# A change to a kernel

A Trainium2 kernel in raw Bass. Each change is traced through the code before it is run; then its result is given, and at the end why.

## The inputs

From the reference program:

~~~python
D_MODEL = 1024
BATCH = 1
SEQ = 2048
DEPTH = 1
D_MIX = D_MODEL
D_REC = D_MIX // 2
D_ATT = D_MIX - D_REC
N_LRU_BLOCKS = 8
LRU_BLOCK = D_REC // N_LRU_BLOCKS
LRU_C = 8.0
CONV_WIDTH = 4
HEAD_DIM = 64
N_HEADS = D_ATT // HEAD_DIM
DILATED_PATTERNS = ((128, 1), (512, 4), (2048, 16))
ROPE_THETA = 10000.0
NORM_EPS = 1e-6
NEG_INF = -1e30
D_IN_PROJ = 2 * D_REC + 4 * D_ATT
SPLIT_IDX = (D_REC, 2 * D_REC, 2 * D_REC + D_ATT, 2 * D_REC + 2 * D_ATT, 2 * D_REC + 3 * D_ATT)
DEPTH_2 = 2
GRID_W = 64
CTX_LEN = 256
BRANCH = 256
MIX_WIDTH = 4 * BRANCH
CONV_K = 3
ATT_HEADS = 4
ATT_KV_HEADS = 2
Q_BLOCK = 128
HG_HEADS = 4
HG_DK = BRANCH // HG_HEADS
HG_DV = BRANCH // HG_HEADS
HG_CHUNK = 64
FN_GROUPS = 4
FN_DIM = BRANCH // FN_GROUPS
EPS = 1e-6
IN_SPLITS = (256, 256, 256, 256,
             256, 128, 128, 256,
             256, 256, 256, 256, 256,
             256, 256)
IN_COLS = 3584
_drawn_inputs = setup_inputs
def setup_inputs(seed=0):
    out = dict(first_inputs(seed))
    for name, value in second_inputs(seed + 1).items():
        if name != "x":
            out[name + "_2"] = value
    return out
def setup_inputs(seed=0):
    import zlib
    import numpy as np
    out = dict(_drawn_inputs(seed))
    spreads = {}
    factors = {'conv_b': 3.954,
     'b_rg_a': 30.417,
     'b_rg_x': 8.0,
     'ctx_2': 8.0,
     'c_ctx_2': 8.0,
     'b_mod_2': 2.754,
     'q_norm_g_2': 8.0,
     'k_norm_g_2': 8.0,
     'hgrn_lb_2': 6.21,
     'hgrn_norm_g_2': 4.027}
    for name, (base, spread) in spreads.items():
        noise = np.random.default_rng([zlib.crc32(name.encode()), seed]).standard_normal(out[name].shape)
        drawn = base * np.exp(spread * noise) if base else spread * noise
        out[name] = __import__('jax').numpy.asarray(drawn.astype(out[name].dtype))
    for name, factor in factors.items():
        out[name] = (out[name] * factor).astype(out[name].dtype)
    return out
~~~

## The kernel

This version passes the check below. Parts that the changes do not touch are left out, as marked.

~~~python
from contextlib import ExitStack, contextmanager
import numpy as np
import concourse.bass as bass
from concourse import mybir
F32 = mybir.dt.float32
F32R = mybir.dt.float32r
I32 = mybir.dt.int32
ALU = mybir.AluOpType
ACT = mybir.ActivationFunctionType
AXX = mybir.AxisListType.X
P = 128
D = 1024
S = 2048
KT = D // P
NT = S // P
CH = 512
GC = 256
# ... lines 18 to 22 left out
HD = 64
# ... lines 24 to 28 left out
        self.h, self.base = handle, 0
    def at(self, n):
        return self.base + n
class Env:
    def __init__(self, nc, A):
        self.nc, self.A = nc, A
# ... lines 35 to 41 left out
    def sem(self, name):
        if name not in self.sems:
            if self.free:
                self.sems[name] = self.free.pop()
            else:
                self.made += 1
                self.sems[name] = Sem(self.stack.enter_context(self.nc.semaphore(f"{name}_{self.made}")))
        return self.sems[name]
# ... lines 50 to 53 left out
        before = set(self.sems)
        yield
        self.retire(*sorted(n for n in self.sems if n not in before and n not in LASTING))
    def sb(self, ctx, name, shape, dt=F32):
        self.n_names += 1
        return ctx.enter_context(self.nc.sbuf_tensor(f"{name}_{self.n_names}", shape, dt))
# ... lines 60 to 62 left out
    def banks(self, ctx, name, n):
        self.n_names += 1
        return [ctx.enter_context(self.nc.psum_tensor(f"{name}{i}_{self.n_names}", [P, CH], F32)) for i in range(n)]
    def load_groups(self, eng, upto):
        for g in range(self.loaded, min(upto, len(self.groups))):
            if g >= 2:
                eng.wait_ge(self.sem("w_used").h, g - 1)
            ap, c0 = self.groups[g]
            eng.dma_start(self.wring[:, g % 2, :, :],
                          ap[:, c0:c0 + GC].rearrange("(k p) c -> p k c", p=P)).then_inc(self.sem(f"w_loaded{g % 2}").h, 16)
        self.loaded = max(self.loaded, min(upto, len(self.groups)))
    def group_here(self, eng, g):
        eng.wait_ge(self.sem(f"w_loaded{g % 2}").h, 16 * (g // 2 + 1))
        return self.wring[:, g % 2, :, :]
class Link:
    def __init__(self, eng, sem):
        self.eng, self.sem, self.n = eng, sem, 0
    def __call__(self, ins):
        self.n += 1
        ins.then_inc(self.sem.h, 1)
# ... lines 83 to 89 stand in the diff
        ("norm_g_2", A["norm_g_2"], 16), ("conv_b", A["conv_b"], 4), ("b_rg_a", A["b_rg_a"], 4), ("b_rg_x", A["b_rg_x"], 4),
        ("lru_lambda", A["lru_lambda"], 4), ("conv_w", A["conv_w"], 16), ("norm_rec", A["norm_rec"], 4),
        ("norm_att", A["norm_att"], 4), ("b_ada", A["b_ada"], 24),
        ("b_mod_2", A["b_mod_2"], 48), ("conv_w_2", A["conv_w_2"], 12), ("hgrn_lb_2", A["hgrn_lb_2"], 8),
        ("hgrn_norm_g_2", A["hgrn_norm_g_2"], 4),
    ]
    place, tile, at = {}, 0, 0
    for name, _, n in rows:
        if at + n > P:
            tile, at = tile + 1, 0
        place[name] = (tile, at)
        at += n
    used = [max((p[1] + n) for (name, _, n), p in ((r, place[r[0]]) for r in rows) if p[0] == t) for t in range(tile + 1)]
# ... lines 103 to 110 stand in the diff
        ang = env.sb(ctx, "angle", [P, NT, 32])
        nn = env.sb(ctx, "turns", [P, NT, 32])
# ... lines 113 to 142 stand in the diff
            dve.memset(env.mhalf[:, :], -0.5)
            dve.memset(env.ones[:, :], 1.0).then_inc(env.sem("ones_set").h, 1)
            dve.wait_ge(ld.h, n_ld)
            dve.tensor_copy(env.levmask[:, :, :, :], levm[:, :, :, :])
            dve.tensor_copy(posf[:, :], posi[:, :]).then_inc(env.sem("pos_float").h, 1)
            dve.wait_ge(tr.h, 1)
            for t in range(nt):
                ins = dve.tensor_copy(env.vcols[:, t, 0:used[t]], ps[:, t * P:t * P + used[t]])
            ins.then_inc(ev.h, 1)
            dve.memset(env.eps[:, :], EPS)
            dve.wait_ge(ev.h, 1)
# ... lines 154 to 160 stand in the diff
            link(dve.tensor_scalar(nn[:, :, :], nn[:, :, :], -MAGIC, None, ALU.add))
            for part in TWO_PI_PARTS:
                link(dve.scalar_tensor_tensor(out=ang[:, :, :], in0=nn[:, :, :], scalar=-part, in1=ang[:, :, :],
# ... lines 164 to 169 left out
            for half in range(2):
                dve.tensor_copy(env.cosF[:, :, half, :], t1[:, :, :])
# ... lines 172 to 175 left out
            lam = env.cols("lru_lambda", 4)
# ... lines 177 to 182 left out
                link(dve.tensor_tensor(acc, acc, z2, ALU.mult))
                link(dve.tensor_scalar(acc, acc, 1.0 / n, None, ALU.add))
            link(dve.tensor_tensor(acc, acc, z, ALU.mult))
# ... lines 186 to 197 stand in the diff
            act.activation(env.sp[:, 0, :], env.sp[:, 4, :], ACT.Exp, scale=-1.0).then_inc(env.sem("lam_exp").h, 1)
            act.wait_ge(env.sem("lb_diff").h, 1)
            act.activation(env.lb[:, 0, :, :], env.lb[:, 2, :, :], ACT.Sigmoid).then_inc(env.sem("lb_done").h, 1)
            act.activation(env.lb[:, 1, :, :], env.lb[:, 2, :, :], ACT.Sigmoid, scale=-1.0).then_inc(env.sem("lb_done").h, 1)
# ... lines 202 to 275 stand in the diff
        for q in range(0, n, 4):
# ... lines 277 to 290 stand in the diff
        block = ctx.enter_context(nc.Block())
# ... lines 292 to 297 stand in the diff
            env.load_groups(sp, env.next_group + 2)
        @block.scalar
        def _(act):
            def evac(gi):
                g0, m, col, mod = groups[gi]
                for j in range(4):
                    k = 2 * j
                    act.wait_ge(tb.h, tb.at(8 * gi + k + 1))
                    act.activation(hT[:, k, col:col + m * P], ps[0][j % 2][:, 0:m * P], ACT.Identity,
                                   bias=mod[1][:, k:k + 1], scale=mod[0][:, k:k + 1]).then_inc(ev[0].h, 1)
            for i in range(len(tiles)):
                act.wait_ge(xl[i % RX].h, xl[i % RX].at(16 * (i // RX + 1)))
                if i >= 2:
                    act.wait_ge(sq.h, sq.at(i - 1))
                act.activation(junk[:, i % 2, :], x[:, i % RX, :], ACT.Square, accum_out=st[:, 0, i:i + 1]).then_inc(sq.h, 1)
# ... lines 313 to 316 left out
        def _(pool):
            for i in range(len(tiles)):
                pool.wait_ge(ms.h, ms.at(i + 1))
                pool.tensor_tensor(st[:, 2, i:i + 1], st[:, 1, i:i + 1], env.mhalf[:, :], ALU.pow).then_inc(rs.h, 1)
        @block.vector
        def _(dve):
            def evac(gi):
                g0, m, col, mod = groups[gi]
                for j in range(4):
                    k = 2 * j + 1
                    dve.wait_ge(tb.h, tb.at(8 * gi + k + 1))
                    dve.tensor_scalar(hT[:, k, col:col + m * P], ps[1][j % 2][:, 0:m * P], mod[0][:, k:k + 1],
                                      mod[1][:, k:k + 1], ALU.mult, ALU.add).then_inc(ev[1].h, 1)
            def mean(i):
                dve.wait_ge(sq.h, sq.at(i + 1))
                dve.tensor_scalar(st[:, 1, i:i + 1], st[:, 0, i:i + 1], 1.0 / D, EPS, ALU.mult, ALU.add).then_inc(ms.h, 1)
            mean(0)
            for i in range(len(tiles)):
# ... lines 335 to 337 left out
                dve.tensor_scalar(x[:, i % RX, :], x[:, i % RX, :], st[:, 2, i:i + 1], None, ALU.mult).then_inc(xn.h, 1)
# ... lines 339 to 345 left out
        def _(pe):
            for gi, (g0, m, col, mod) in enumerate(groups):
                pe.wait_ge(xn.h, xn.at(g0 + m))
                for k in range(KT):
                    n = 4 * gi + k // 2
                    if n >= 2:
                        pe.wait_ge(ev[k % 2].h, ev[k % 2].at(n - 1))
                    for j in range(m):
                        mm = pe.transpose(ps[k % 2][n % 2][:, j * P:(j + 1) * P],
                                          x[:, (g0 + j) % RX, k * P:(k + 1) * P], env.ident[:, :])
                    mm.then_inc(tb.h, 1)
# ... lines 357 to 361 left out
def stage_recurrent(env, hT, yaT, sumsq):
    nc, A = env.nc, env.A
# ... lines 364 to 369 left out
    with ExitStack() as ctx:
# ... lines 371 to 383 left out
        block = ctx.enter_context(nc.Block())
        @block.sync
        def _(sp):
            sp.wait_ge(env.sem("wg_zero").h, 1)
            for g, name in enumerate(("w_rg_a", "w_rg_x")):
                for b in range(8):
                    r = HD * (b % 2)
                    sp.dma_start(wg[r:r + HD, g, b // 2, r:r + HD], A[name][0, b, :, :]).then_inc(env.sem("wg_loaded").h, 16)
            env.load_groups(sp, g0 + 6)
# ... lines 393 to 437 left out
        def _(act):
            def take_x(c, q):
# ... lines 440 to 443 left out
                act.activation(xp[:, 3 + q * CH:3 + (q + 1) * CH], psx[n % 2][:, :], ACT.Copy).then_inc(xe.h, 1)
            def take_g(c, q):
# ... lines 446 to 449 left out
                act.activation(gs[:, c % 2, q * CH:(q + 1) * CH], psg[n % 2][:, :], ACT.Silu).then_inc(ge.h, 1)
# ... lines 451 to 453 left out
            for c in range(CT):
                if c >= 1:
                    act.wait_ge(ss.h, ss.at(c))
                for g, (dst, key) in enumerate(((rr, "b_rg_a"), (ii, "b_rg_x"))):
                    for q in range(NCH):
                        n = (2 * c + g) * NCH + q
                        act.wait_ge(gm.h, gm.at(n + 1))
                        act.activation(dst[:, q * CH:(q + 1) * CH], psr[n % 2][:, :], ACT.Sigmoid,
                                       bias=env.cols(key, 4)[:, c:c + 1]).then_inc(sg.h, 1)
# ... lines 463 to 478 left out
        def _(pool):
            pool.memset(wg[:, :, :, :], 0.0).then_inc(env.sem("wg_zero").h, 1)
            for c in range(CT):
                pool.wait_ge(sg.h, sg.at((2 * c + 2) * NCH))
                pool.wait_ge(cv.h, cv.at(c + 1))
                pool.tensor_tensor(ii[:, :], ii[:, :], xc[:, :], ALU.mult).then_inc(ix.h, 1)
        @block.vector
        def _(dve):
            link = Link(dve, env.sem("dve_chain"))
# ... lines 488 to 523 left out
def stage_qkvg(env, hT, QT, KTt, v_d, gb_d):
# ... lines 525 to 532 left out
    with ExitStack() as ctx:
# ... lines 534 to 537 left out
        ps = env.banks(ctx, "ps_proj", 4)
        pt = env.banks(ctx, "ps_qk", 2)
        block = ctx.enter_context(nc.Block())
        @block.sync
        def _(sp):
            env.load_groups(sp, g0 + 8)
            for i in range(NRO):
                sp.wait_ge(dv[i].h, dv[i].at(16 * (4 * NT // NRO)))
        @block.tensor
        def _(pe):
            def turn(b):
                st_n = 4 * (b + 1)
                pe.wait_ge(st.h, st.at(st_n))
                for pr in range(2):
                    n = 2 * b + pr
                    if n >= 2:
                        pe.wait_ge(tc.h, tc.at(n - 1))
                    for j in range(4):
                        mm = pe.transpose(pt[n % 2][:, j * P:(j + 1) * P], nat[:, (4 * b + j) % NRN, pr * P:(pr + 1) * P],
                                          env.ident[:, :])
                    mm.then_inc(tq.h, 1)
# ... lines 559 to 579 left out
        def _(act):
            def copy_turned(b):
                for pr in range(2):
# ... lines 583 to 586 left out
                    act.activation(dst, pt[n % 2][:, :], ACT.Copy, scale=-(HD ** -0.5) if g < 2 else 1.0).then_inc(tc.h, 1)
# ... lines 588 to 592 left out
            for u in range(4 * NT):
# ... lines 594 to 596 left out
                act.activation(vb[:, u % NRO, :], ps[u % 4][:, 0:GC], ACT.Copy if u < 2 * NT else ACT.Silu).then_inc(av.h, 1)
# ... lines 598 to 620 left out
        def _(pool):
            for r in range(4 * NT):
                pool.wait_ge(rd.h, rd.at(r + 1))
                if r >= NRN:
                    pool.wait_ge(tq.h, tq.at(2 * ((r - NRN) // 4) + 2))
                pool.tensor_tensor(nat[:, r % NRN, :], ta[:, r % 2, :], tb[:, r % 2, :], ALU.add).then_inc(st.h, 1)
# ... lines 627 to 631 left out
def stage_dilated(env, vspace, QT, KTt, v_d, res_d, mod_d):
# ... lines 633 to 655 left out
    with ExitStack() as ctx:
        V = vspace[:, :, :].rearrange("p (b x) s -> p b (x s)", b=2).rearrange("p b (t c) -> p b t c", c=H1 * HD)
        sc = env.sb(ctx, "scores", [P, 2, 4, 2 * P])
        pr = sc
# ... lines 660 to 666 left out
        ps = env.banks(ctx, "ps_score", 4)
        pt = env.banks(ctx, "ps_pt", 2)
        pv = env.banks(ctx, "ps_pv", 2)
        block = ctx.enter_context(nc.Block())
        @block.sync
        def _(sp):
# ... lines 673 to 699 left out
            for u in range(1, U, 2):
# ... lines 701 to 707 left out
                rows = res_d[p][q0:q0 + dil * (P - 1) + 1:dil, :]
# ... lines 709 to 716 left out
        def _(pe):
# ... lines 718 to 728 left out
            def turn(u):
                w = plan[u][5]
                pe.wait_ge(ex.h, ex.at(4 * (u + 1)))
                for b in range(2):
                    if u >= 1:
                        c = (tc0, tc1)[b]
                        pe.wait_ge(c.h, c.at(u))
                    for j in range(2):
                        for x in range(w):
                            mm = pe.transpose(pt[b][:, (j * w + x) * P:(j * w + x + 1) * P],
                                              pr[:, u % 2, 2 * b + j, x * P:(x + 1) * P], env.ident[:, :])
                    mm.then_inc(tm.h, 1)
# ... lines 741 to 779 left out
        def _(dve):
# ... lines 781 to 799 left out
            def keep(u):
# ... lines 801 to 803 left out
                row, got = mrow[:, y % 2, :], pv[u % 2][:, GC:2 * GC]
# ... lines 805 to 853 left out
def stage_output1(env, yaT, sumsq, res_d, gb_d, gate, h_d, gate_d, mod_d):
    nc, A = env.nc, env.A
# ... lines 856 to 859 left out
    ld = [env.sem(f"o_rows{i}") for i in range(NB)]
# ... lines 861 to 869 left out
    with ExitStack() as ctx:
# ... lines 871 to 894 left out
        block = ctx.enter_context(nc.Block())
        quad = lambda t: t.rearrange("p (a b) -> p a b", b=P)
        @block.sync
        def _(sp):
            def load_rows(t):
                if t >= NB:
                    sp.wait_ge(yb.h, yb.at(t - NB + 1))
                rows = slice(t * P, (t + 1) * P)
# ... lines 903 to 932 left out
        def _(pool):
# ... lines 934 to 937 left out
            for t in range(NT + 2):
                if t < NT:
# ... lines 940 to 944 left out
                    R = r[:, t % NB, :, :]
# ... lines 946 to 958 left out
        def _(pe):
            def turn(t):
                pe.wait_ge(yb.h, yb.at(t + 1))
                if t >= 1:
                    pe.wait_ge(tcl.h, tcl.at(t))
                for j in range(4):
                    mm = pe.transpose(pT[:, j * P:(j + 1) * P], ybn[:, t % 2, j * P:(j + 1) * P], env.ident[:, :])
                mm.then_inc(tm.h, 1)
            def part(v, x, banks, hi, lo, done):
                for half in range(2):
                    cols = slice(half * CH, (half + 1) * CH)
# ... lines 970 to 1052 left out
        def _(dve):
            link = Link(dve, env.sem("dve_chain"))
            def weigh(t):
# ... lines 1056 to 1067 left out
                for p in range(3):
                    rows = R[:, p, 0:o].rearrange("p (h e) -> p h e", e=HD)
                    ins = dve.tensor_tensor(rows, rows, s[:, 7 + p, :, None].to_broadcast([P, H1, HD]), ALU.mult)
                ins.then_inc(rm.h, 1)
            def modulation():
# ... lines 1073 to 1079 left out
                for l in range(2):
                    gain = env.vcols[:, gt, go + 8 * l:go + 8 * l + 8]
                    for v in range(2):
                        mods = env.mods[f"l{l}"]
# ... lines 1084 to 1095 left out
            for t in range(NT + 2):
                if 1 <= t < NT:
                    weigh(t)
                if t >= 2:
# ... lines 1100 to 1103 left out
                    for half in range(2):
                        sl = slice(half * CH, (half + 1) * CH)
# ... lines 1106 to 1133 left out
CTX = 256
W = S + CTX
WT = W // P
CHUNKS = [(q * CH, CH) for q in range(S // CH)] + [(S, CTX)]
class Split:
    def __init__(self, env, ctx, hT, jobs, KS, NB):
        self.KS, self.NB = KS, NB
        self.env, self.hT, self.jobs, self.g0 = env, hT, jobs, env.next_group
# ... lines 1142 to 1146 left out
        self.ps = env.banks(ctx, "ps_proj", 8)
# ... lines 1148 to 1152 left out
        self.first = [min(x for x, (g, _) in enumerate(self.chunks) if g == gg) * (KT // KS) for gg in range(len(jobs))]
# ... lines 1154 to 1160 left out
        env, KS, NB = self.env, self.KS, self.NB
# ... lines 1162 to 1184 left out
        env, KS, NB = self.env, self.KS, self.NB
# ... lines 1186 to 1211 left out
        env, KS, NB = self.env, self.KS, self.NB
# ... lines 1213 to 1243 left out
    def close(self):
        n, g = len(self.steps), len(self.jobs)
        for s_, c_ in ((self.fhs, n), (self.fls, n), (self.whs, 2 * g), (self.wls, 2 * g), (self.stp, n)):
            s_.base += c_
        for e, s_ in self.out.items():
            s_.base += sum(1 for gg, _ in self.chunks if self.jobs[gg][2] == e)
        self.env.next_group += g
# ... lines 1251 to 1254 left out
        block = ctx.enter_context(nc.Block())
# ... lines 1256 to 1264 left out
        def _(sp):
            env.load_groups(sp, proj.g0 + 3 + 1)
        @block.tensor
        def _(pe):
            proj.tensor(pe)
        @block.scalar
        def _(act):
            proj.scalar(act, take)
        @block.vector
        def _(dve):
            proj.vector(dve, None)
# ... lines 1276 to 1278 left out
def stage_hgrn_scan(env, layer, d, hT, qT, vN, oT, out_ctx):
    nc, A = env.nc, env.A
# ... lines 1281 to 1292 left out
    with ExitStack() as ctx:
# ... lines 1294 to 1306 left out
        block = ctx.enter_context(nc.Block())
# ... lines 1308 to 1310 left out
        def slots():
# ... lines 1312 to 1317 left out
        def _(sp):
            env.load_groups(sp, g + 1 + 1)
        @block.tensor
        def _(pe):
# ... lines 1322 to 1354 left out
            def turn(s, pr):
                n = steps[s][1]
                pe.wait_ge(up[pr].h, up[pr].at(ups(s + 1)))
                if s + 1 < NSTEP:
                    pe.wait_ge(sg[pr].h, sg[pr].at(2 * s + 4))
                for i in range(n):
                    mm = pe.transpose(pf[pr][:, i * P:(i + 1) * P], kb[:, s % 2, pr, i * P:(i + 1) * P], env.ident[:, :])
                mm.then_inc(tm[pr].h, 1)
# ... lines 1363 to 1411 left out
        def _(act):
# ... lines 1413 to 1420 left out
            def keep(s, pr, ph):
# ... lines 1422 to 1424 left out
                for h in range(2):
                    for b in range(P // (2 * x)):
                        rows = slice(2 * x * b + x * kh, 2 * x * b + x * kh + x)
# ... lines 1428 to 1478 left out
        def _(dve):
# ... lines 1480 to 1496 left out
            def keep(s, pr, ph):
                n = steps[s][1]
                x = 1 << max(ph - 1, 0)
                half = kh if ph == 0 else qh
# ... lines 1501 to 1551 left out
    for pr in range(2):
# ... lines 1553 to 1558 left out
def stage_hgrn_norm(env, layer, oT, zT, chunks):
    nc = env.nc
    units = [(pr, c) for pr in range(2) for c in chunks]
    sq, mm_, rt, rc, sd, yo = (env.sem(n) for n in ("o_squared", "o_mean", "o_root", "o_recip", "o_scaled", "o_gated"))
    with ExitStack() as ctx:
        o2 = env.sb(ctx, "o_sq", [P, 2, CH])
        rr = env.sb(ctx, "o_rms", [P, 2, CH])
        ps = env.banks(ctx, "ps_on", 2)
        block = ctx.enter_context(nc.Block())
# ... lines 1568 to 1584 left out
        def _(pe):
            for u, (pr, (c0, n)) in enumerate(units):
                pe.wait_ge(sq.h, sq.at(u + 1))
                if u >= 2:
                    pe.wait_ge(rt.h, rt.at(u - 1))
                pe.matmul(ps[u % 2][:, 0:n], env.headmean[:, :], o2[:, u % 2, 0:n], start=True, stop=True).then_inc(mm_.h, 1)
        @block.vector
        def _(dve):
            for u, (pr, (c0, n)) in enumerate(units):
                o = oT[:, pr, c0:c0 + n]
                dve.wait_ge(rt.h, rt.at(u + 1))
                dve.reciprocal(rr[:, u % 2, 0:n], rr[:, u % 2, 0:n]).then_inc(rc.h, 1)
                dve.wait_ge(rc.h, rc.at(u + 1))
                dve.scalar_tensor_tensor(out=o, in0=o, scalar=gains[:, 2 * layer + pr:2 * layer + pr + 1],
                                         in1=rr[:, u % 2, 0:n], op0=ALU.mult, op1=ALU.mult).then_inc(sd.h, 1)
        @block.gpsimd
        def _(pool):
            for u, (pr, (c0, n)) in enumerate(units):
                o = oT[:, pr, c0:c0 + n]
                pool.wait_ge(sd.h, sd.at(u + 1))
                pool.tensor_tensor(o, o, zT[:, pr, c0:c0 + n], ALU.mult).then_inc(yo.h, 1)
    for s_ in (sq, mm_, rt, rc, sd, yo):
        s_.base += len(units)
def stage_qkv2(env, layer, hT, q_d, room, spare, KA, KB, VN, qtiles):
    nc, A = env.nc, env.A
# ... lines 1610 to 1612 left out
    NQ, NK = 3, 4
# ... lines 1614 to 1617 left out
    with ExitStack() as ctx:
# ... lines 1619 to 1622 left out
        take, at = {}, 0
# ... lines 1624 to 1629 left out
        ps = env.banks(ctx, "ps_proj", 4)
        pt = env.banks(ctx, "ps_k", NK)
        block = ctx.enter_context(nc.Block())
        ld = env.sem("axial_loaded")
        @block.sync
        def _(sp):
            sp.dma_start(cs[:, :, :, :], A["k_axial"]).then_inc(ld.h, 16)
            sp.dma_start(gn[:, 0, :], A["q_norm_g_2"][layer:layer + 1, :].to_broadcast([P, HD])).then_inc(ld.h, 16)
            sp.dma_start(gn[:, 1, :], A["k_norm_g_2"][layer:layer + 1, :].to_broadcast([P, HD])).then_inc(ld.h, 16)
            env.load_groups(sp, g0 + 2)
            for t in range(qtiles):
                sp.wait_ge(st.h, st.at(t + 1))
                sp.dma_start(q_d[t * P:(t + 1) * P, :], qn[:, t % NQ, :]).then_inc(qs[t % NQ].h, 16)
            env.load_groups(sp, g0 + 2 + 1)
            for i in range(NQ):
                sp.wait_ge(qs[i].h, qs[i].at(16 * len(range(i, qtiles, NQ))))
        @block.tensor
        def _(pe):
            def turn(u):
                g, t, nh = units[u]
                if g == 0:
                    return
                pe.wait_ge(st.h, st.at(u + 1))
                if t >= NK:
                    pe.wait_ge(kl.h, kl.at(t - NK + 1))
                for kv in range(2):
                    mm = pe.transpose(pt[t % NK][:, kv * P:(kv + 1) * P], nat[:, t % NK, kv * P:(kv + 1) * P], env.ident[:, :])
                mm.then_inc(tq.h, 1)
# ... lines 1658 to 1676 left out
        def _(act):
# ... lines 1678 to 1690 left out
            one = env.ones[HD:HD + 1, None, :].to_broadcast([1, WT, P])
# ... lines 1692 to 1706 left out
            link = Link(dve, env.sem("dve_chain"))
# ... lines 1708 to 1778 left out
def stage_attend(env, hT, q_d, room, KA, KB, VN, aT, spare, with_ctx, zchunks):
# ... lines 1780 to 1783 left out
    G = len(groups)
    slots = [(g, j) for g, (_, _, nk) in enumerate(groups) for j in range(nk)]
    N = len(slots)
    first = [slots.index((g, 0)) for g in range(G)] + [N]
# ... lines 1788 to 1803 left out
        at = [1 + x * (nk - 3) // n for x in range(n)]
        here = [x for x in range(n) if at[x] == j]
        return here[:1], here[1:]
    sums = [2 * sum(1 for _, j in slots[:s + 1] if j >= 1) for s in range(N)]
# ... lines 1808 to 1810 left out
    pa, dn, rc = env.sem("sum_pool"), env.sem("sum_mm"), env.sem("sum_recip")
    oc, og, ow = env.sem("att_copied"), env.sem("att_gated"), env.sem("att_weighted")
    zm, ze = env.sem("az_mm"), env.sem("az_out")
    with ExitStack() as ctx:
# ... lines 1815 to 1825 left out
        def pair(name):
            env.n_names += 1
            return ctx.enter_context(nc.psum_tensor(f"{name}_{env.n_names}", [P, 2, CH], F32))
# ... lines 1829 to 1832 left out
        block = ctx.enter_context(nc.Block())
# ... lines 1834 to 1836 left out
        def _(sp):
            for n in range(2 * G):
                if n >= 1:
                    sp.wait_ge(qt.h, qt.at(n))
                tile = groups[n // 2][0] // P + n % 2
                sp.dma_start(qd[:, :], q_d[tile * P:(tile + 1) * P, :]).then_inc(ql.h, 16)
                if n == 0:
                    env.load_groups(sp, g0 + 1 + 1)
# ... lines 1845 to 1967 left out
        def _(act):
# ... lines 1969 to 1974 left out
            def row(g, t):
# ... lines 1976 to 2087 left out
def stage_fourier(env, hT, uT, yT, with_ctx, zt_d):
    nc, A = env.nc, env.A
# ... lines 2090 to 2102 left out
    with ExitStack() as ctx:
# ... lines 2104 to 2110 left out
        ps = env.banks(ctx, "ps_in", 2)
        pa = env.banks(ctx, "ps_ch", 2)
        pb = env.banks(ctx, "ps_t1", 2)
        pc = env.banks(ctx, "ps_t2", 2)
        block = ctx.enter_context(nc.Block())
# ... lines 2116 to 2140 left out
        def _(pe):
# ... lines 2142 to 2172 left out
            half = len(units) // 2
# ... lines 2174 to 2212 left out
        def _(act):
# ... lines 2214 to 2221 left out
            def channels_out(b):
# ... lines 2223 to 2225 left out
                act.activation(ch_view(b, 0), pa[0][:, 0:3 * P].rearrange("p (s c) -> p s c", s=3), ACT.Copy).then_inc(a_ev.h, 1)
            half = len(units) // 2
# ... lines 2228 to 2231 left out
            for b in range(NB):
# ... lines 2233 to 2240 left out
                act.activation(z[:, b % 2, :], pb[b % 2][:, :], ACT.Copy).then_inc(b_ev.h, 1)
# ... lines 2242 to 2247 left out
        def _(dve):
# ... lines 2249 to 2254 left out
            for q in range(NB // 4):
                dve.wait_ge(c_mm.h, c_mm.at(4 * (q + 1)))
                for m in range(2):
                    y = yT[:, m, 0:S].rearrange("p (b a) -> p a b", a=NB)[:, 4 * q:4 * q + 4, :]
                    dve.tensor_tensor(y, y, pc[m][:, :].rearrange("p (a b) -> p a b", b=P), ALU.mult).then_inc(c_ev.h, 1)
            if with_ctx:
# ... lines 2261 to 2264 left out
                for m in range(2):
                    dve.tensor_tensor(yT[:, m, S:W], yT[:, m, S:W], pc[m][:, 0:CTX], ALU.mult).then_inc(c_ev.h, 1)
# ... lines 2267 to 2277 left out
def stage_conv(env, layer, hT, yT, with_ctx):
    nc = env.nc
    chunks = CHUNKS if with_ctx else CHUNKS[:-1]
    N = len(chunks)
    gt = env.sem("conv_gated")
    w3 = env.cols("conv_w_2", 12)
    with ExitStack() as ctx:
        edge = env.sb(ctx, "left_edges", [P, 2, N])
        tmp = env.sb(ctx, "taps", [P, 2, CH])
# ... lines 2287 to 2289 left out
        block = ctx.enter_context(nc.Block())
        @block.sync
        def _(sp):
            env.load_groups(sp, proj.g0 + 4)
        @block.tensor
        def _(pe):
            proj.tensor(pe)
        @block.scalar
        def _(act):
            def take(act, g, chunk, banks):
                c0, n = chunk
                x = chunks.index(chunk)
                if g == 3 and x >= 1:
                    act.wait_ge(gt.h, gt.at(x))
                for m, bank in enumerate(banks):
                    if g == 0:
                        ins = act.activation(yT[:, m, c0:c0 + n], bank[:, 0:n], ACT.Copy)
                    else:
                        ins = act.activation(zb[:, m, 0:n], bank[:, 0:n], ACT.Silu)
                return ins
            proj.scalar(act, take)
        @block.gpsimd
        def _(pool):
            for x, (c0, n) in enumerate(chunks):
                pool.wait_ge(act_out.h, act_out.at(N + x + 1))
                pool.wait_ge(dve_out.h, dve_out.at(N + x + 1))
                y = yT[:, :, c0:c0 + n]
                pool.tensor_tensor(y, y, zb[:, :, 0:n], ALU.mult).then_inc(gt.h, 1)
        @block.vector
        def _(dve):
            link = Link(dve, env.sem("dve_chain"))
# ... lines 2321 to 2357 left out
def stage_output2(env, yT, w_ap, pieces, final):
    nc, A = env.nc, env.A
    tiles = [(src, dst, t, col0 + t * P, gi) for gi, (src, dst, n, col0, _) in enumerate(pieces) for t in range(n)]
# ... lines 2361 to 2367 left out
    with ExitStack() as ctx:
# ... lines 2369 to 2379 left out
        ps = [env.banks(ctx, f"ps_o{i}", 2) for i in range(2)]
        block = ctx.enter_context(nc.Block())
        @block.sync
        def _(sp):
# ... lines 2384 to 2392 left out
            for i, (_, _, _, _, gd_) in enumerate(pieces):
                sp.dma_start(g_[:, i, :], gd_.to_broadcast([P, D])).then_inc(gl.h, 16)
            if final:
                sp.dma_start(fg[:, :], A["final_g_2"].rearrange("(a d) -> a d", a=1).to_broadcast([P, D])).then_inc(gl.h, 16)
# ... lines 2397 to 2410 left out
        def _(pe):
            for i, (src, dst, t, col, gi) in enumerate(tiles):
# ... lines 2413 to 2415 left out
                for half in range(2):
                    sl = slice(half * CH, (half + 1) * CH)
# ... lines 2418 to 2425 left out
        def _(dve):
            link = Link(dve, env.sem("dve_chain"))
# ... lines 2428 to 2439 left out
            dve.wait_ge(gl.h, gl.at(16 * (len(pieces) + (1 if final else 0))))
            for i, (src, dst, t, col, gi) in enumerate(tiles):
# ... lines 2442 to 2446 left out
                for half in range(2):
                    sl = slice(half * CH, (half + 1) * CH)
# ... lines 2449 to 2453 left out
                if final:
                    dve.wait_ge(sq.h, sq.at(i + 1))
                    dve.tensor_scalar(st[:, 1, i:i + 1], st[:, 0, i:i + 1], 1.0 / D, EPS, ALU.mult, ALU.add).then_inc(ms.h, 1)
# ... lines 2457 to 2461 left out
        def _(act):
            def high(i):
# ... lines 2464 to 2466 left out
                act.activation(yh[:, i % 2, :, :], yT[:, :, col:col + P], ACT.Copy).then_inc(yhs.h, 1)
            high(0)
            for k in range(KT):
                act.wait_ge(wl[k % 4].h, wl[k % 4].at(16 * (k // 4 + 1 + (k % 4 in (2, 3)))))
                act.activation(whi[:, k, :], raw[:, k % 4, :], ACT.Copy).then_inc(whs.h, 1)
# ... lines 2472 to 2481 left out
            def _(pool):
                for i in range(NTI):
                    pool.wait_ge(ms.h, ms.at(i + 1))
                    pool.tensor_tensor(st[:, 2, i:i + 1], st[:, 1, i:i + 1], env.mhalf[:, :], ALU.pow).then_inc(pw.h, 1)
# ... lines 2486 to 2501 left out
def program(nc, A, upto=99, layers=(0, 1), skip1=False):
    env = Env(nc, A)
    env.next_group = 0
    with env.stack:
        top = env.stack
        env.cols = lambda key, n: env.vcols[:, env.place[key][0], env.place[key][1]:env.place[key][1] + n]
        env.ident = env.sb(top, "ident", [P, P])
        env.vcols = env.sb(top, "vcols", [P, 2, P])
        env.ones = env.sb(top, "ones", [P, P])
        env.mhalf = env.sb(top, "minus_half", [P, 1])
        env.levmask = env.sb(top, "level_masks", [P, 2, 6, P // 2], mybir.dt.uint8)
        env.headmean = env.sb(top, "head_mean", [P, P])
        env.eps = env.sb(top, "eps", [P, 1])
        env.lb = env.sb(top, "lower_bounds", [P, 3, 2, 2])
        env.csilu = env.sb(top, "c_silu", [P, 24])
        env.wring = env.sb(top, "weight_ring", [P, 2, KT, GC])
        env.mods = {t: env.sb(top, f"mod_{t}", [P, 2, 2, KT]) for t in ("one", "l0", "l1")}
        v_d = nc.dram_tensor("v_rows", [S, H1 * HD], F32, kind="Internal").ap()
        gb_d = nc.dram_tensor("gb_rows", [S, H1 * HD], F32, kind="Internal").ap()
        mod_d = nc.dram_tensor("mod_rows", [4, 2 * 3 * KT, P], F32, kind="Internal").ap()
        res_d = [nc.dram_tensor(f"res{p}", [S, RW], F32, kind="Internal").ap() for p in range(3)]
        gate_d = [[nc.dram_tensor(f"gate{l}{v}", [1, D], F32, kind="Internal").ap() for v in range(2)] for l in range(2)]
        h_d = A["out"] if upto == 1 else nc.dram_tensor("h_rows", [S, D], F32, kind="Internal").ap()
# ... lines 2525 to 2527 left out
        with ExitStack() as one:
            env.mask1 = env.sb(one, "mask1", [P, 2 * P])
            env.invf = env.sb(one, "inv_freq", [P, 32])
            env.sp = env.sb(one, "softplus", [P, 5, 4])
            env.nsp = env.sb(one, "decay_scale", [P, 4])
            gate = env.sb(one, "gate1", [P, D])
            yaT = env.sb(one, "ya_t", [P, CT, S])
            sumsq = env.sb(one, "ya_sumsq", [P, NT])
            with ExitStack() as pr:
                hT = env.sb(pr, "h_t", [P, KT, S])
                with ExitStack() as tables:
                    env.cosF = env.sb(tables, "cos", [P, NT, 2, 32])
# ... lines 2540 to 2550 stand in the diff
                        KTt = env.sb(qk, "k_t", [P, 4, S])
                        stage_qkvg(env, hT, QT, KTt, v_d, gb_d)
                        stage_dilated(env, hT, QT, KTt, v_d, res_d, mod_d)
            with env.stage():
                stage_output1(env, yaT, sumsq, res_d, gb_d, gate, h_d, gate_d, mod_d)
# ... lines 2556 to 2560 left out
        zt_d = nc.dram_tensor("t2_rows", [P, 16, 2 * GC], F32, kind="Internal").ap()
        q_d = nc.dram_tensor("q_rows", [W, 4 * P], F32, kind="Internal").ap()
        h1_d = nc.dram_tensor("h1_rows", [S, D], F32, kind="Internal").ap()
        c1_d = nc.dram_tensor("c1_rows", [CTX, D], F32, kind="Internal").ap()
        rows = [(h_d, A["ctx_2"][0]), (h1_d, c1_d)]
        for l in layers:
            tag = f"l{l}"
            h_in, c_in = rows[l]
            with ExitStack() as lay:
                env.y_at = nc.sbuf_base
                yT = env.sb(lay, "y_t", [P, KT, W])
                feat = ExitStack()
                hT = env.sb(feat, "h_t", [P, KT, W])
                m = env.mods[tag]
# ... lines 2575 to 2577 left out
                vN = yT[:, 2:4, :].rearrange("p a (t c) -> p (a t) c", c=GC)
                with env.stage():
                    stage_norm(env, hT, [(h_in, NT, 0, (m[:, 0, 0, :], m[:, 0, 1, :])),
                                         (c_in, CTX // P, S, (m[:, 1, 0, :], m[:, 1, 1, :]))])
                with env.stage():
                    stage_hgrn_in(env, hT, yT[:, 0:2, :], vN, yT[:, 6:8, :], chunks)
                for d in range(2):
                    with env.stage():
                        stage_hgrn_scan(env, l, d, hT, yT[:, 0:2, :], vN, yT[:, 4:6, :], with_ctx)
# ... lines 2587 to 2595 left out
                pieces = [(h_in, A["out"] if l == 1 else h1_d, NT, 0, gate_d[l][0])]
# ... lines 2597 to 2600 left out
def constants():
    i = np.arange(P)
    ident = np.eye(P, dtype=np.float32)
    mask1 = np.zeros((P, 2 * P), np.float32)
    mask1[:, :P][i[None, :] < i[:, None]] = BIG
    mask1[:, P:][i[None, :] > i[:, None]] = BIG
    invf = (np.float32(10000.0) ** (-np.arange(32, dtype=np.float32) / np.float32(32))).astype(np.float32)[None]
# ... lines 2608 to 2623 left out
    two = lambda m: np.kron(np.eye(2), m)
# ... lines 2625 to 2636 left out
    pc = 2 * np.pi * np.outer(tc, tc) / CTX
# ... lines 2638 to 2645 left out
def kernel(**inputs):
# ... lines 2647 to 2651 left out
    arrays, A = {}, {}
    for name, value in given.items():
        a = np.ascontiguousarray(value)
        arrays[f"in_{name}_dram"] = a
        A[name] = nc.dram_tensor(f"in_{name}_dram", a.shape, mybir.dt.from_np(a.dtype), kind="ExternalInput").ap()
    A["out"] = nc.dram_tensor("out_dram", (S, D), F32, kind="ExternalOutput").ap()
# ... lines 2658 to 2660 left out
~~~

## The check

Each version is built for the chip and then run in the instruction-level simulator with its race detector on. The run must end, and the outputs must be finite and agree with the reference within bounds. A version can fail by a data race, a semaphore race, a deadlock, NaN or inf, wrong values, a read of memory that it has not written, or a refusal by the build. The simulator fills memory that was never written with NaN and refuses most reads of bytes that still belong to an earlier tile.

## Change 1, to the kernel above

~~~diff
--- before.py
+++ after.py
@@ -83,7 +83,7 @@
         self.eng.wait_ge(self.sem.h, self.sem.at(self.n))
     def close(self):
         self.sem.base += self.n
-def stage_vectors(env, slots):
+def stage_first(env, slots, gate, x):
     nc, A = env.nc, env.A
     rows = [
         ("c", A["c"], 8), ("c_2", A["c_2"], 8), ("c_ctx_2", A["c_ctx_2"], 8), ("norm_pre", A["norm_pre"], 8),
@@ -103,8 +103,17 @@
     env.place = place
     nt = tile + 1
     assert nt == 2
+    NCV = 24
+    assert [place[n] for n in ("c", "c_2", "c_ctx_2")] == [(0, 0), (0, 8), (0, 16)]
     ld, tr, ev = env.sem("vec_loaded"), env.sem("vec_turned"), env.sem("vec_copied")
+    cld, ct, pr = env.sem("c_loaded"), env.sem("c_turned"), env.sem("pos_read")
+    mwu, rc, bd, tn = env.sem("mod_w_used"), env.sem("mod_row"), env.sem("gate_row"), env.sem("mod_turned")
+    order = (4, 5, 0, 1, 2, 3)
     with ExitStack() as ctx:
+        row = env.sb(ctx, "mod_rows", [1, 4, MC])
+        brow = env.sb(ctx, "gate_bias", [P, D])
+        mul = env.sb(ctx, "gate_gain", [P, D])
+        tmp = env.sb(ctx, "mod_tmp", [P, 16])
         vr = env.sb(ctx, "vrows", [P, nt, P])
         posi = env.sb(ctx, "pos_int", [NT, P], I32)
         posf = env.sb(ctx, "pos_rows", [NT, P])
@@ -113,30 +122,65 @@
         t1 = env.sb(ctx, "rest", [P, NT, 32])
         pc = env.sb(ctx, "pos_cols", [P, NT])
         levm = env.sb(ctx, "level_masks_in", [P, 2, 6, P // 2])
-        ps, ps2 = env.banks(ctx, "ps_vec", 2)
+        ps = env.banks(ctx, "ps_vec", 1)[0]
+        pm = env.banks(ctx, "ps_mod", MG)
+        pt = env.banks(ctx, "ps_cols", 1)[0]
+        ps2 = pm[3]
         block = ctx.enter_context(nc.Block())
-        consts = [(env.ident, A["k_ident"]), (env.mask1, A["k_mask1"]), (env.invf, A["k_invf"].to_broadcast([P, 32])),
+        consts = [(env.mask1, A["k_mask1"]), (env.invf, A["k_invf"].to_broadcast([P, 32])),
                   (levm, A["k_levmask"]), (env.headmean, A["k_headmean"])]
         @block.sync
         def _(sp):
+            sp.dma_start(env.ident[:, :], A["k_ident"]).then_inc(cld.h, 16)
             for name, ap, n in rows:
                 t, r = place[name]
                 names = "abcd"[:len(ap.shape)]
                 flat = ap if len(ap.shape) == 1 else ap.rearrange(f"{' '.join(names)} -> ({' '.join(names)})")
-                sp.dma_start(vr[r:r + n, t, :], flat.rearrange("(r c) -> r c", c=P)).then_inc(ld.h, 16)
+                sp.dma_start(vr[r:r + n, t, :], flat.rearrange("(r c) -> r c", c=P))\
+                  .then_inc((cld if t == 0 and r < NCV else ld).h, 16)
             sp.dma_start(posi[:, :], A["positions"].rearrange("a (t p) -> (a t) p", p=P)).then_inc(ld.h, 16)
             for dst, src in consts:
                 sp.dma_start(dst[(slice(None),) * len(dst.shape)], src).then_inc(ld.h, 16)
-            load_mod_groups(env, sp, 0, slots)
-        n_ld = 16 * (len(rows) + 1 + len(consts))
+            load_mod_groups(env, sp, 0, slots, order)
+            sp.dma_start(brow[:, :], A["b_ada"][:, 2 * D:].to_broadcast([P, D])).then_inc(bd.h, 16)
+            sp.dma_start(mul[:, :], A["norm_post"].to_broadcast([P, D])).then_inc(bd.h, 16)
+            for i in range(XR):
+                sp.dma_start(x[:, i, :], A["x"][0, i * P:(i + 1) * P, :]).then_inc(env.sem(f"x_loaded{i}").h, 16)
+            env.load_groups(sp, env.next_group + 2)
+        n_ld = 16 * (len(rows) - 3 + 1 + len(consts))
         @block.tensor
         def _(pe):
+            pe.wait_ge(cld.h, 64)
+            pe.transpose(pt[:, 16:16 + NCV], vr[0:NCV, 0, :], env.ident[0:NCV, 0:NCV]).then_inc(ct.h, 1)
             pe.wait_ge(ld.h, n_ld)
             for t in range(nt):
                 mm = pe.transpose(ps[:, t * P:t * P + used[t]], vr[0:used[t], t, :], env.ident[0:used[t], 0:used[t]])
             mm.then_inc(tr.h, 1)
             pe.wait_ge(env.sem("pos_float").h, 1)
             pe.transpose(ps2[:, 0:NT], posf[:, :], env.ident[0:NT, 0:NT]).then_inc(tr.h, 1)
+            def turn(g):
+                pe.wait_ge(rc.h, 2 * g + 2)
+                for m in range(4):
+                    mm = pe.transpose(pt[:, 4 * g + m:4 * g + m + 1], row[0:1, g, m * P:(m + 1) * P], env.ident[0:1, 0:1])
+                mm.then_inc(tn.h, 1)
+            pe.wait_ge(env.sem("csilu").h, 1)
+            for g in order:
+                pe.wait_ge(env.sem(f"mod_w{g}").h, 32)
+                if g == 3:
+                    pe.wait_ge(pr.h, 1)
+                for k in range(KT):
+                    if g >= 4:
+                        mm = pe.matmul(pm[g][:, :], env.csilu[:, k:k + 1].to_broadcast([P, P]), slots[g][:, k, :],
+                                       start=(k == 0), stop=(k == KT - 1))
+                    else:
+                        for h in range(2):
+                            mm = pe.matmul(pm[g][HD * h:HD * (h + 1), h * GC:(h + 1) * GC],
+                                           env.csilu[:, k:k + 1].to_broadcast([P, HD]), slots[g][:, k, h * GC:(h + 1) * GC],
+                                           start=(k == 0), stop=(k == KT - 1))
+                mm.then_inc(mwu.h, 1)
+                if 1 <= g <= 3:
+                    turn(g - 1)
+            turn(3)
         @block.vector
         def _(dve):
             link = Link(dve, env.sem("dve_chain"))
@@ -154,7 +198,8 @@
             lbc = env.cols("hgrn_lb_2", 8).rearrange("p (d l m) -> p d l m", d=2, l=2)
             dve.tensor_tensor(env.lb[:, 2, :, :], lbc[:, :, 1, :], lbc[:, :, 0, :], ALU.subtract).then_inc(env.sem("lb_diff").h, 1)
             dve.wait_ge(tr.h, 2)
-            link(dve.tensor_copy(pc[:, :], ps2[:, 0:NT]))
+            dve.tensor_copy(pc[:, :], ps2[:, 0:NT]).then_inc(pr.h, 1)
+            dve.wait_ge(pr.h, 1)
             link(dve.tensor_tensor(ang[:, :, :], pc[:, :, None].to_broadcast([P, NT, 32]),
                                    env.invf[:, None, :].to_broadcast([P, NT, 32]), ALU.mult))
             link(dve.tensor_scalar(nn[:, :, :], ang[:, :, :], 1.0 / (2 * np.pi), MAGIC, ALU.mult, ALU.add))
@@ -186,12 +231,24 @@
             link(dve.tensor_scalar(z, lam, -1.0, 0.0, ALU.mult, ALU.max))
             link(dve.scalar_tensor_tensor(out=acc, in0=acc, scalar=2.0, in1=z, op0=ALU.mult, op1=ALU.add))
             link(dve.tensor_scalar(env.nsp[:, :], acc, -8.0, None, ALU.mult))
+            dve.wait_ge(bd.h, 32)
+            for h in range(2):
+                sl = slice(h * MC, (h + 1) * MC)
+                dve.wait_ge(mwu.h, 1 + h)
+                link(dve.tensor_tensor(gate[:, sl], pm[4 + h][:, :], brow[:, sl], ALU.add))
+                link(dve.tensor_tensor(gate[:, sl], gate[:, sl], mul[:, sl], ALU.mult))
+            dve.wait_ge(tn.h, 4)
+            link(dve.tensor_tensor(tmp[:, :], pt[:, 0:16], env.cols("b_ada", 24)[:, 0:16], ALU.add))
+            link(dve.tensor_copy(env.mods["one"][:, 0, 1, :], tmp[:, 0:8]))
+            link(dve.scalar_tensor_tensor(out=env.mods["one"][:, 0, 0, :], in0=tmp[:, 8:16], scalar=1.0,
+                                          in1=env.cols("norm_pre", 8), op0=ALU.add, op1=ALU.mult))
             link.close()
         @block.scalar
         def _(act):
-            load_mod_groups(env, act, 1, slots)
+            load_mod_groups(env, act, 1, slots, order)
+            act.wait_ge(ct.h, 1)
+            act.activation(env.csilu[:, :], pt[:, 16:16 + NCV], ACT.Silu).then_inc(env.sem("csilu").h, 1)
             act.wait_ge(ev.h, 1)
-            act.activation(env.csilu[:, :], env.vcols[:, place["c"][0], 0:24], ACT.Silu).then_inc(env.sem("csilu").h, 1)
             lam = env.cols("lru_lambda", 4)
             act.activation(env.sp[:, 4, :], lam, ACT.Abs).then_inc(env.sem("act_chain").h, 1)
             act.wait_ge(env.sem("act_chain").h, 1)
@@ -202,74 +259,28 @@
             act.wait_ge(env.sem("angle_ready").h, 1)
             act.activation(t1[:, :, :], t1[:, :, :], ACT.Sin).then_inc(env.sem("sines").h, 1)
             act.activation(ang[:, :, :], ang[:, :, :], ACT.Sin).then_inc(env.sem("sines").h, 1)
+            for n, g in enumerate(order):
+                if g < 4:
+                    act.wait_ge(mwu.h, n + 1)
+                    for h in range(2):
+                        act.activation(row[0:1, g, h * GC:(h + 1) * GC],
+                                       pm[g][HD * h:HD * h + 1, h * GC:(h + 1) * GC], ACT.Copy).then_inc(rc.h, 1)
         env.sem("act_chain").base += 1
+    mwu.base, rc.base, bd.base, tn.base = MG, 8, 32, 4
+    for g in range(MG):
+        env.sem(f"mod_w{g}").base = 32
 MAGIC = 12582912.0
 PI_F = 3.1415925
 TWO_PI_PARTS = (6.28125, float(np.float32(0.0019350051879882812)), float(2 * np.pi - 6.28125 - 0.0019350051879882812))
 MC = 512
 MG = 3 * D // MC
-def load_mod_groups(env, eng, half, slots):
+XR = 8
+def load_mod_groups(env, eng, half, slots, order):
     ks = slice(half * KT // 2, (half + 1) * KT // 2)
-    for g in range(MG):
+    for g in order:
         eng.dma_start(slots[g][:, ks, :], env.A["w_ada"][0][:, g * MC:(g + 1) * MC].rearrange("(k p) c -> p k c", p=P)[:, ks, :])\
            .then_inc(env.sem(f"mod_w{g}").h, 16)
-def stage_mod(env, slots, gate):
-    nc, A = env.nc, env.A
-    used, rc, bd, tn = env.sem("mod_w_used"), env.sem("mod_row"), env.sem("gate_row"), env.sem("mod_turned")
-    with ExitStack() as ctx:
-        row = env.sb(ctx, "mod_rows", [1, 4, MC])
-        brow = env.sb(ctx, "gate_bias", [P, D])
-        mul = env.sb(ctx, "gate_gain", [P, D])
-        tmp = env.sb(ctx, "mod_tmp", [P, 16])
-        ps = env.banks(ctx, "ps_mod", MG)
-        pt = env.banks(ctx, "ps_cols", 1)[0]
-        block = ctx.enter_context(nc.Block())
-        @block.sync
-        def _(sp):
-            sp.dma_start(brow[:, :], A["b_ada"][:, 2 * D:].to_broadcast([P, D])).then_inc(bd.h, 16)
-            sp.dma_start(mul[:, :], A["norm_post"].to_broadcast([P, D])).then_inc(bd.h, 16)
-            env.load_groups(sp, env.next_group + 2)
-        @block.tensor
-        def _(pe):
-            def turn(g):
-                pe.wait_ge(rc.h, g + 1)
-                for m in range(4):
-                    mm = pe.transpose(pt[:, 4 * g + m:4 * g + m + 1], row[:, g, m * P:(m + 1) * P], env.ident[0:1, 0:1])
-                mm.then_inc(tn.h, 1)
-            pe.wait_ge(env.sem("csilu").h, 1)
-            for g in range(MG):
-                pe.wait_ge(env.sem(f"mod_w{g}").h, 32)
-                for k in range(KT):
-                    mm = pe.matmul(ps[g][:, :], env.csilu[:, k:k + 1].to_broadcast([P, P]), slots[g][:, k, :],
-                                   start=(k == 0), stop=(k == KT - 1))
-                mm.then_inc(used.h, 1)
-                if 1 <= g <= 4:
-                    turn(g - 1)
-        @block.scalar
-        def _(act):
-            for g in range(4):
-                act.wait_ge(used.h, g + 1)
-                act.activation(row[:, g, :], ps[g][0:1, :], ACT.Copy).then_inc(rc.h, 1)
-        @block.vector
-        def _(dve):
-            link = Link(dve, env.sem("dve_chain"))
-            dve.wait_ge(env.sem("vec_copied").h, 1)
-            dve.wait_ge(bd.h, 32)
-            dve.wait_ge(tn.h, 4)
-            link(dve.tensor_tensor(tmp[:, :], pt[:, 0:16], env.cols("b_ada", 24)[:, 0:16], ALU.add))
-            link(dve.tensor_copy(env.mods["one"][:, 0, 1, :], tmp[:, 0:8]))
-            link(dve.scalar_tensor_tensor(out=env.mods["one"][:, 0, 0, :], in0=tmp[:, 8:16], scalar=1.0,
-                                          in1=env.cols("norm_pre", 8), op0=ALU.add, op1=ALU.mult))
-            for h in range(2):
-                sl = slice(h * MC, (h + 1) * MC)
-                dve.wait_ge(used.h, 5 + h)
-                link(dve.tensor_tensor(gate[:, sl], ps[4 + h][:, :], brow[:, sl], ALU.add))
-                link(dve.tensor_tensor(gate[:, sl], gate[:, sl], mul[:, sl], ALU.mult))
-            link.close()
-    used.base, rc.base, bd.base, tn.base = MG, 4, 32, 4
-    for g in range(MG):
-        env.sem(f"mod_w{g}").base = 32
-def stage_norm(env, hT, pieces):
+def stage_norm(env, hT, pieces, rows=None):
     nc = env.nc
     tiles, groups = [], []
     for src, n, col0, mod in pieces:
@@ -277,14 +288,14 @@
             m = min(4, n - q)
             groups.append((len(tiles), m, col0 + q * P, mod))
             tiles += [(src, q + j) for j in range(m)]
-    RX = 8
+    RX = XR
     xl = [env.sem(f"x_loaded{i}") for i in range(RX)]
     sq, ms, rs, xn, tb = env.sem("x_squared"), env.sem("x_mean"), env.sem("x_rstd"), env.sem("x_normed"), env.sem("x_turned")
     ev = [env.sem("turn_copied_act"), env.sem("turn_copied_dve")]
     last_of = {g0 + m - 1: gi for gi, (g0, m, _, _) in enumerate(groups)}
     group_of = [gi for gi, (_, m, _, _) in enumerate(groups) for _ in range(m)]
     with ExitStack() as ctx:
-        x = env.sb(ctx, "x_rows", [P, RX, D])
+        x = rows if rows is not None else env.sb(ctx, "x_rows", [P, RX, D])
         junk = env.sb(ctx, "x_junk", [P, 2, D])
         st = env.sb(ctx, "x_stat", [P, 3, len(tiles)])
         ps = [env.banks(ctx, "ps_turn_a", 2), env.banks(ctx, "ps_turn_d", 2)]
@@ -292,6 +303,8 @@
         @block.sync
         def _(sp):
             for i, (src, t) in enumerate(tiles):
+                if i < RX and rows is not None:
+                    continue
                 if i >= RX:
                     sp.wait_ge(tb.h, tb.at(8 * group_of[i - RX] + 8))
                 sp.dma_start(x[:, i % RX, :], src[t * P:(t + 1) * P, :]).then_inc(xl[i % RX].h, 16)
@@ -2540,11 +2553,13 @@
                     env.sinF = env.sb(tables, "sin", [P, NT, 2, 32])
                     slots = [hT[:, :, i * MC:(i + 1) * MC] for i in range(4)]
                     slots += [yaT[:, 2 * i:2 * i + 2, :].rearrange("p a (b c) -> p (a b) c", c=MC) for i in range(2)]
-                    stage_vectors(env, slots)
-                    stage_mod(env, slots, gate)
+                    first = ExitStack()
+                    x_rows = env.sb(first, "x_rows", [P, XR, D])
+                    stage_first(env, slots, gate, x_rows)
                     env.retire("gate_row", "mod_row", "mod_turned", "mod_w_used", *(f"mod_w{g}" for g in range(MG)))
                     m = env.mods["one"]
-                    stage_norm(env, hT, [(A["x"][0], NT, 0, (m[:, 0, 0, :], m[:, 0, 1, :]))])
+                    stage_norm(env, hT, [(A["x"][0], NT, 0, (m[:, 0, 0, :], m[:, 0, 1, :]))], x_rows)
+                    first.close()
                     stage_recurrent(env, hT, yaT, sumsq)
                     with ExitStack() as qk:
                         QT = env.sb(qk, "q_t", [P, 4, S])
~~~

### Trace

1. The hunks, in order.
 - `stage_vectors` becomes `stage_first(env, slots, gate, x)`.
 - New semaphores `cld`, `ct`, `pr`, with `mwu`, `rc`, `bd`, `tn` moved in; buffers `row`, `brow`, `mul`, `tmp` moved in too.
 - Banks: `ps` (1), `pm` (6), `pt` (1), `ps2 = pm[3]`.
 - Sync: ident and the three c vectors count on `cld`; bias, gain, eight x tiles and two weight groups follow. `n_ld` changes.
 - Tensor: early transpose to `pt[:, 16:40]`; modulation matmuls in `order`, split into two 64-row halves for g < 4; `turn`.
 - Vector: `pc` copy on `pr`; gate and mods at the end.
 - Scalar: `csilu` from `pt`; row copies at the end.
 - Bases; `load_mod_groups` takes `order`; `stage_mod` removed.
 - `stage_norm` takes `rows` and skips the first eight loads.
 - The call site allocates `x_rows` and closes it after the norm.

2. Do the load counts agree? `place` puts c at (0,0), c_2 at (0,8), c_ctx_2 at (0,16), and the next row starts at 24. The test `r < NCV` with t = 0 selects exactly three, so `cld` reaches 16 × 4 = 64, the awaited value. `ld` gets len(rows) − 3 vectors, one positions load and four constants. That equals `n_ld`. Every wait takes the full total, so partial DMA completions cannot satisfy it.

3. Who reads ident or early `vr` rows without `cld`? Both are read by the tensor queue, which passes `cld` first. `vr[0:used[t], t, :]` follows `ld` too. Later DMA rows land on partitions other than 0..23 of tile 0.

4. Bank total: 1 + 6 + 1 = 8, the whole of PSUM. It fits.

5. Is `pm[3]` shared safely? The position transpose writes `ps2`; the vector queue waits `tr` 2, copies, and increments `pr`. The tensor queue executes `if g == 3: pe.wait_ge(pr.h, 1)` before matmuls into that bank. The increment rides on the copy, so the read has ended. The next vector operation reading `pc` also waits `pr` 1.

6. Is `pt` shared safely? The first transpose fills columns 16..39. ACT waits `ct` 1, reads 24 columns into `csilu`, and increments. The tensor queue waits `csilu` before all matmuls and thus before `turn(0)`. Vector reads columns 0..15 only after `tn` 4, which follows the last transpose. No two engines meet in that bank.

7. The split matmul. For g = 0, h = 0 writes partitions 0..63, columns 0..255; h = 1 writes partitions 64..127, columns 256..511. The two accumulation groups alternate over k = 0..7 in one bank, each with `start` at k = 0. Does the second start clear the first sum's bits? The Trainium skill's PSUM page limits the clear to the bank times the quadrants written: quadrants 0–1 against 2–3. They do not meet. Output partition 64 with 64 columns is a 32-aligned column tile, and K = 128 gives a single row tile. Each column tile sees the same broadcast c, so any row of each half holds the product.
 ACT reads row 0 of columns 0..255 and row 64 of columns 256..511, exactly the written regions, into `row[0:1, g, ...]`. Input and output start at partitions 64 and 0, both quadrant starts; the operands are fp32.

8. Counts and order. `mwu` after g = 4,5,0,1,2,3 is 1..6. Vector waits 1 and 2 for `pm[4]` and `pm[5]`, matching `gate[:, 0:512]` and `[512:1024]`. ACT enumerates the same order: g = 0 has n = 2, waiting 3; g = 1 waits 4; g = 3 waits 6. `rc` rises by 2 per g, and `turn(g)` waits 2g + 2: 2, 4, 6, 8. `turn(0..2)` come after g = 1..3, then `turn(3)`. `tn` ends at 4. The bases 6, 8, 32, 4 match.

9. Could the merged queues wait in a circle? PE stops at `turn(0)` until ACT reaches its row loop. ACT first needs `ev`, `lb_diff`, and `angle_ready`, all produced by vector. Vector needs only `tr` 1 and 2 before the angles, and PE issued both before the modulation. Vector's new waits on `mwu` and `tn` sit at its tail, after its printed angle work. PE's `pr` wait needs vector only past `tr` 2. So the chain runs forward. Some vector lines are left out, but the context places the angle and softplus work ahead of the new tail.

10. Does `csilu` get the right bytes? Rows 0..23 of `vr` transpose to 24 columns, c then c_2 then c_ctx_2, the order formerly taken from `vcols`. The removed `vec_copied` wait guarded `b_ada` and `norm_pre`; vector itself already passed `ev` 1 after writing them. `bd` 32 covers bias and gain. Each gate and mods step goes through `link`, which waits for the preceding result. Each has at most one PSUM tensor input.

11. The x hand-over. Eight loads write slots 0..7 with tiles 0..7, each on its `x_loaded{i}`, to 16. Norm skips those and ACT waits `16 * (0 + 1)` on the same names and buffer. Tile 8 waits `tb` for the group holding tile 0, then takes the semaphore to 32. The total per semaphore is unchanged, so a base update counting tiles stays right. `x_rows` lives until `first.close()`, after norm and before `stage_recurrent` allocates.

12. Is there room for `x_rows` beside the first stage? Per partition: hT 65,536, yaT 32,768, wring 16,384, cos and sin 8,192, gate 4,096, small constants about 5 KiB, x_rows 32,768, and stage buffers about 28 KiB. That is near 193,000 of about 212,992. The margin exceeds 5 KiB.

13. Weight slots live in hT and yaT; norm writes hT only in a later block, while all six `mwu` increments feed consumers that finish in this one (gate on `mwu` 1 and 2, rows up to 6). The `mod_w` wait of 32 takes both queues' halves in full.

14. No fault stands. The riskiest new access is the matmul into `pm[3]` over the position transpose, closed by `pe.wait_ge(pr.h, 1)`; next is the two-half accumulation, closed by disjoint quadrants. The forecast is a pass, with residual doubt in the left-out lines.

Verdict before the run: it passes the check (chance of passing: 88 in 100).

### Result

The version passed the check.

## Why change 1 passed

A near version failed with a data race:

~~~text
PsumBankConflict: PSUM bank conflict (core 0): PE WRITE(ps_cols0_39) and the earlier PE WRITE(ps_cols0_39) both use PSUM bank 7, partitions 0-31, and nothing orders them: the earlier instruction is PE instruction #54 and engine PE is only synchronized with PE instructions through #36. PSUM collision: two Tensor Engine matmuls from different row tiles (stationary operands at SBUF partitions 0 and 64, tiling mode 32x128) write the same PSUM bank quadrant (partitions 0-127 and 0-127) without ordering. The PE array runs different row tiles of one tiling mode concurrently; on trn2 this is NRT error 1004 (PSUM_COLLISION) at 4 or more fp32 columns per matmul and silently wrong sums at 1-2 columns.
[cut]
~~~

From that version to this one:

~~~diff
--- before.py
+++ after.py
@@ -111,5 +111,5 @@
     order = (4, 5, 0, 1, 2, 3)
     with ExitStack() as ctx:
-        row = env.sb(ctx, "mod_rows", [P, 4, MC])
+        row = env.sb(ctx, "mod_rows", [1, 4, MC])
         brow = env.sb(ctx, "gate_bias", [P, D])
         mul = env.sb(ctx, "gate_gain", [P, D])
@@ -162,7 +162,5 @@
                 pe.wait_ge(rc.h, 2 * g + 2)
                 for m in range(4):
-                    r = HD * (m // 2)
-                    mm = pe.transpose(pt[:, 4 * g + m:4 * g + m + 1], row[r:r + 1, g, m * P:(m + 1) * P],
-                                      env.ident[r:r + 1, r:r + 1])
+                    mm = pe.transpose(pt[:, 4 * g + m:4 * g + m + 1], row[0:1, g, m * P:(m + 1) * P], env.ident[0:1, 0:1])
                 mm.then_inc(tn.h, 1)
             pe.wait_ge(env.sem("csilu").h, 1)
@@ -266,5 +264,5 @@
                     act.wait_ge(mwu.h, n + 1)
                     for h in range(2):
-                        act.activation(row[HD * h:HD * h + 1, g, h * GC:(h + 1) * GC],
+                        act.activation(row[0:1, g, h * GC:(h + 1) * GC],
                                        pm[g][HD * h:HD * h + 1, h * GC:(h + 1) * GC], ACT.Copy).then_inc(rc.h, 1)
         env.sem("act_chain").base += 1
~~~

The easiest place to break it was `turn`, where four one-column transposes per group go back to back into the single bank `pt`. `row[0:1, g, m * P:(m + 1) * P]` with `env.ident[0:1, 0:1]` keeps it right: every transpose takes its operands from partition 0, so all use one row tile.

The near version set `r = HD * (m // 2)`, so m = 0, 1 sat on partition 0 and m = 2, 3 on partition 64. The message reports two PE writes of `ps_cols0_39` in bank 7, unordered, from stationary operands at partitions 0 and 64. That is a pair of `turn` transposes: nothing else writes `pt` from partition 64, and the early transpose into `pt` lies behind the `csilu` wait.

The rule is in the message and in the Trainium skill's PSUM page: different row tiles may not write one bank × quadrant at the same time. PE queue order does not cover it.

The repair lies in the ACT copy and in `turn`, which now reads only partition 0. The copy still reads the modulation product at row `HD * h` but writes `row[0:1, ...]`, moving the second half from partition 64 to 0. The product's split into 64-partition halves stays safe for another reason: K = 128 is one row tile, and each half's `start` clears other quadrants. On a chip, not run.

The trace in hindsight. The forecast was right, but the deciding place was passed over. Step 7 tests row tiles for the product matmuls ("K = 128 gives a single row tile") and records that ACT writes `row[0:1, g, ...]`. It never asks the row-tile question of the transposes in `turn`; steps 6 and 8 check only `pt` ordering and counts there. Step 9 is false in "Vector needs only `tr` 1 and 2 before the angles": the code also has `dve.wait_ge(ld.h, n_ld)`, `dve.wait_ge(ev.h, 1)` and `dve.wait_ge(pr.h, 1)`. No cycle follows. The pass settles, for the simulator, the split accumulation and the position bank, and it shows that the buffers fit. Steps 9, 11 and 12 rested partly on left-out lines.

To carry over. When a change places small transpose or matmul operands at different start partitions, check whether those of different row tiles write one PSUM bank quadrant without a semaphore between them.
